# A change to a kernel

A Trainium2 kernel in Tile for eight cores. Each change is traced through the code before it is run; then its result is given, and at the end why.

## The inputs

From the reference program:

~~~python
D_MODEL = 1024
BATCH = 1
SEQ = 256
DEPTH = 2
ATTN_HEADS = 8
HEAD_DIM = 64
ATTN_WIDTH = ATTN_HEADS * HEAD_DIM
CONV_GROUPS = 8
CONV_WIDTH = D_MODEL - ATTN_WIDTH
CONV_KERNEL = 31
MIX_IN = 3 * ATTN_WIDTH + 2 * CONV_WIDTH
ROPE_THETA = 10000.0
MOBA_BLOCK = 256
MOBA_TOPK = 3
MOBA_Q_CHUNK = 32
PEER_HEADS = 8
PEER_NKEYS = 128
PEER_EXPERTS = PEER_NKEYS * PEER_NKEYS
PEER_QDIM = 256
PEER_HALF = PEER_QDIM // 2
PEER_TOPK = 16
PEER_TOK_CHUNK = 128
DEEPNORM_ALPHA = (2 * DEPTH) ** 0.25
DEEPNORM_BETA = (8 * DEPTH) ** -0.25
LN_EPS = 1e-5
kernel_name = "hymba_moba_conformer_peer_deepnorm"
_drawn_inputs = setup_float32
def setup_float32(seed: int = 0) -> dict:
    key = jax.random.key(0)
    ks = jax.random.split(key, 16)
    f32 = jnp.float32
    x = jax.random.normal(ks[0], (BATCH, SEQ, D_MODEL), f32)
    col_scale = jnp.concatenate([
        jnp.ones((2 * ATTN_WIDTH,), f32),
        jnp.full((ATTN_WIDTH,), DEEPNORM_BETA, f32),
        jnp.ones((2 * CONV_WIDTH,), f32)])
    w_in = jax.random.normal(ks[1], (DEPTH, D_MODEL, MIX_IN), f32) * D_MODEL ** -0.5 * col_scale
    conv_w = jax.random.normal(ks[2], (DEPTH, CONV_KERNEL, CONV_WIDTH), f32) * CONV_KERNEL ** -0.5
    conv_b = 0.01 * jax.random.normal(ks[3], (DEPTH, CONV_WIDTH), f32)
    conv_ln_g = 1.0 + 0.01 * jax.random.normal(ks[4], (DEPTH, CONV_WIDTH), f32)
    conv_ln_b = 0.01 * jax.random.normal(ks[5], (DEPTH, CONV_WIDTH), f32)
    w_out = jax.random.normal(ks[6], (DEPTH, D_MODEL, D_MODEL), f32) * D_MODEL ** -0.5 * DEEPNORM_BETA
    ln1_g = 1.0 + 0.01 * jax.random.normal(ks[7], (DEPTH, D_MODEL), f32)
    ln1_b = 0.01 * jax.random.normal(ks[8], (DEPTH, D_MODEL), f32)
    peer_wq = jax.random.normal(ks[9], (DEPTH, D_MODEL, PEER_HEADS * PEER_QDIM), f32) * D_MODEL ** -0.5
    peer_keys = jax.random.normal(ks[10], (DEPTH, PEER_HEADS, 2, PEER_NKEYS, PEER_HALF), f32) * PEER_HALF ** -0.5
    peer_u = jax.random.normal(ks[11], (DEPTH, PEER_EXPERTS, D_MODEL), f32) * D_MODEL ** -0.5
    peer_v = jax.random.normal(ks[12], (DEPTH, PEER_EXPERTS, D_MODEL), f32) * DEEPNORM_BETA
    ln2_g = 1.0 + 0.01 * jax.random.normal(ks[13], (DEPTH, D_MODEL), f32)
    ln2_b = 0.01 * jax.random.normal(ks[14], (DEPTH, D_MODEL), f32)
    return {"x": x, "w_in": w_in, "conv_w": conv_w, "conv_b": conv_b,
            "conv_ln_g": conv_ln_g, "conv_ln_b": conv_ln_b, "w_out": w_out,
            "ln1_g": ln1_g, "ln1_b": ln1_b, "peer_wq": peer_wq, "peer_keys": peer_keys,
            "peer_u": peer_u, "peer_v": peer_v, "ln2_g": ln2_g, "ln2_b": ln2_b}
def setup_float32(seed=0):
    import zlib
    import numpy as np
    out = dict(_drawn_inputs(seed))
    spreads = {}
    factors = {'conv_b': 2.841, 'conv_ln_g': 3.419, 'conv_ln_b': 3.476}
    for name, (base, spread) in spreads.items():
        noise = np.random.default_rng([zlib.crc32(name.encode()), seed]).standard_normal(out[name].shape)
        drawn = base * np.exp(spread * noise) if base else spread * noise
        out[name] = __import__('jax').numpy.asarray(drawn.astype(out[name].dtype))
    for name, factor in factors.items():
        out[name] = (out[name] * factor).astype(out[name].dtype)
    return out
def setup_inputs():
    return {k: jnp.asarray(v).astype(jnp.bfloat16) for k, v in setup_float32(0).items()}
~~~

## The kernel

This version passes the check below. Parts that the changes do not touch are left out, as marked.

~~~python
import contextlib
import numpy as np
import concourse.bass as bass
from concourse import mybir
from concourse.masks import make_causal_mask, make_identity
F32 = mybir.dt.float32
BF16 = mybir.dt.bfloat16
F16 = mybir.dt.float16
I32 = mybir.dt.int32
ALU = mybir.AluOpType
ACTF = mybir.ActivationFunctionType
AX = mybir.AxisListType
P = 128
NC = 8
T = 256
TL = 32
KD = 8
ALPHA = 4.0 ** 0.25
EPS = 1e-5
NEG = -3.0e38
CORES = ("core_a", "core_b", "hbm")
def input_shard_spec():
    return {
        "conv_w": (None, None, CORES),
        "conv_b": (None, CORES),
        "peer_wq": (None, None, CORES),
        "peer_keys": (None, CORES, None, None, None),
        "peer_u": (None, CORES, None),
        "peer_v": (None, CORES, None),
    }
def _rope_tables():
    pos = np.arange(T, dtype=np.float32)
    inv = np.power(np.float32(10000.0), -np.arange(0, 64, 2, dtype=np.float32) / np.float32(64))
    ang = pos[None, :] * inv[:, None]
    c, s = np.cos(ang), np.sin(ang)
    cos = np.concatenate([c, c], 0)
    sin = np.concatenate([-s, s], 0)
    tab = np.zeros((P, 2, T), np.float16)
    tab[:64, 0], tab[64:, 0] = cos * 0.125, cos
    tab[:64, 1], tab[64:, 1] = sin * 0.125, sin
    return tab
def kernel(tc, ins, outs):
    nc = tc.nc
    V, S, G, PE, SP = nc.vector, nc.scalar, nc.gpsimd, nc.tensor, nc.sync
# ... lines 45 to 47 left out
    SYNC = mybir.DependencyInfo(mybir.DependencyClass.Sync, mybir.DependencyReason.DATA)
    es = contextlib.ExitStack()
    with es:
        pool = lambda name, bufs: es.enter_context(tc.sbuf_pool(name=name, bufs=bufs))
        cst = pool("cst", 1)
        xch = pool("xch", 1)
        wk = pool("wk", 1)
        wk2 = pool("wk2", 2)
# ... lines 56 to 58 left out
        ps = es.enter_context(tc.psum_pool(name="ps", bufs=8))
        es.enter_context(tc.manual_schedule())
        cvd = xch.tile([P, 4, TL], F16, name="cvd")
        mxa = xch.tile([P, 4, TL], F16, name="mxa")
        x1d = xch.tile([P, NC, KD, TL], F16, name="x1d")
        tkd = [xch.tile([16, NC, 3, 16], BF16, name=f"tkd{j}") for j in range(2)]
        gd = [xch.tile([P, NC, 16, 16], BF16, name=f"gd{j}") for j in range(2)]
        yd = [xch.tile([P, 1024], BF16, name=f"yd{j}") for j in range(2)]
# ... lines 67 to 69 left out
        wo = wk.tile([P, NC, 1024], BF16, name="wo")
        x_sb = wk.tile([P, 2, 1024], BF16, name="x_sb", tag="gs0")
        SP.dma_start(out=x_sb[:, 0, :], in_=x_in[0, 0:P, :])
        S.dma_start(out=x_sb[:, 1, :], in_=x_in[0, P:2 * P, :])
        S.preload_act_table_set("natural_log_exp_and_others")
        cprm = cst.tile([64, 2, 64], BF16, name="cprm")
        S.dma_start(out=cprm[0:62, 0, :], in_=ins["conv_w"].rearrange("l t c -> (l t) c"))
        S.dma_start(out=cprm[62:64, 0, :], in_=ins["conv_b"][:, :])
        prm = cst.tile([80, P], BF16, name="prm")
# ... lines 79 to 84 left out
        def load_win(l):
            w = wk.tile([P, KD, 576], BF16, name="w_in_t")
            src = w_in[l].rearrange("(k p) c -> p k c", p=P)
            def one(j, c0):
                return lambda: SP.dma_start(out=w[:, :, c0:c0 + 64], in_=src[:, :, bass.ds(pid * 64 + 512 * j, 64)])
            return w, [one(j, c0) for j, c0 in ((4, 384), (3, 256), (0, 0), (1, 64), (2, 512))]
        def prep_win(w, part):
            if part == 0:
                V.tensor_copy(out=w[:, :, 448:512], in_=w[:, :, 384:448])
                V.tensor_copy(out=w[:, :, 320:384], in_=w[:, :, 256:320])
                return
            src = w[:, :, 0:128].rearrange("p k (g h d) -> p k g h d", g=2, h=2)
            dst = w[:, :, 128:256].rearrange("p k (g h d) -> p k g h d", g=2, h=2)
            for h in range(2):
                for g in range(2):
                    V.tensor_copy(out=dst[:, :, g, h, :], in_=src[:, :, g, 1 - h, :])
# ... lines 101 to 104 left out
        rope = cst.tile([P, 2, T], F16, name="rope")
        SP.dma_start(out=rope[:], in_=rope_d[:])
        LQ = []
        def fill(n, inst=None):
            for i in range(n):
                if not LQ:
                    return
                d = LQ.pop(0)()
                if i == 0 and inst is not None:
                    tc.add_manual_dep(d.ins, inst.ins.name, SYNC, reason="pace the prefetch")
        def q_wo(l):
            t = wo
            def one(h, q):
                return lambda: SP.dma_start(
                    out=t[:, 4 * (1 - h) + q, :],
                    in_=w_out[l, 512 * h:512 * h + 512, :].rearrange("(r q p) d -> q r p d", r=NC, q=4)[q])
            LQ.extend(one(h, q) for h in (1, 0) for q in range(4))
        wq_t, ky_t, us, vs = {}, {}, {0: [], 1: []}, {0: [], 1: []}
        def q_wq(l):
            wq_t[l] = t = wk.tile([P, KD, T], BF16, name="wq")
            ky_t[l] = ky = wk.tile([P, 2, P], BF16, name="ky")
            src = ins["peer_wq"][l].rearrange("(k p) c -> p k c", p=P)
            LQ.append(lambda: SP.dma_start(out=ky[:], in_=ins["peer_keys"][l, 0].rearrange("c k d -> k c d")))
            LQ.append(lambda: SP.dma_start(out=t[:, 0:4], in_=src[:, 0:4]))
            LQ.append(lambda: SP.dma_start(out=t[:, 4:8], in_=src[:, 4:8]))
        def q_u(l, a, b):
            def one(e):
                def f():
                    if l == 0 and e >= 8:
                        t = p_v.tile([P, 1024], BF16, name="vt")
                    else:
                        t = p_unat.tile([P, 1024], BF16, name="un")
                    us[l].append(t)
                    return SP.dma_start(out=t[:], in_=ins["peer_u"][l, e * P:(e + 1) * P, :])
                return f
            LQ.extend(one(e) for e in range(a, b))
        def q_v(l, a=0, b=16):
            def one(e):
                def f():
                    t = p_v.tile([P, 1024], BF16, name="vt")
                    vs[l].append(t)
                    return SP.dma_start(out=t[:], in_=ins["peer_v"][l, e * P:(e + 1) * P, :])
                return f
            LQ.extend(one(e) for e in range(a, b))
        q_wo(0)
        q_wq(0)
        q_u(0, 0, 16)
        fill(3)
        for i, n in enumerate(("ln1_g", "ln1_b", "ln2_g", "ln2_b")):
            SP.dma_start(out=prm[16 * i:16 * i + 16, :], in_=ins[n].rearrange("l (k c) -> (l k) c", c=P))
        fill(5)
        wsrc = cst.tile([P, 256], BF16, name="wsrc")
        V.memset(wsrc[:], 0.0)
        ident = cst.tile([P, P], BF16, name="ident")
        make_identity(nc, ident[:])
        cmask = cst.tile([P, P], BF16, name="cmask")
        make_causal_mask(nc, cmask[:], mask_val=-1e30)
        i2 = cst.tile([P, P], BF16, name="i2")
        G.tensor_copy(out=i2[:], in_=ident[:])
        G.tensor_copy(out=i2[0:64, 64:128], in_=ident[0:64, 0:64])
        G.tensor_copy(out=i2[64:128, 0:64], in_=ident[64:128, 64:128])
        ones_d = cst.tile([P, P], BF16, name="ones_d")
        G.memset(ones_d[:], 1.0 / 1024.0)
        ones_c = cst.tile([P, P], BF16, name="ones_c")
        G.memset(ones_c[:], 1.0 / 512.0)
        epst = cst.tile([P, 1], F32, name="epst")
        G.memset(epst[:], EPS)
        onet = cst.tile([P, 1], F32, name="onet")
        G.memset(onet[:], 1.0)
        U = wk.tile([P, 30 + T], F16, name="U")
        G.memset(U[:], 0.0)
        cc = es.enter_context(tc.collective(
            replica_groups=[list(range(8))],
            shared_outs=[cvd[:], mxa[:], x1d[:], tkd[0][:], tkd[1][:], gd[0][:], gd[1][:],
                         yd[0][:], yd[1][:]], sems=24))
        cpt = cst.tile([P, 64], F32, name="cpt")
        def build_w2(l):
            w2 = cst.tile([P, 16], BF16, name=f"w2_{l}")
            V.memset(w2[:], 0.0)
            V.tensor_copy(out=w2[0:64, 0:16], in_=cpt[0:64, 31 * l:31 * l + 31:2])
            V.tensor_copy(out=w2[64:128, 0:15], in_=cpt[64:128, 31 * l + 1:31 * l + 31:2])
            return w2
        def diag(eng, D, w2, a, b):
            eng.tensor_tensor(out=D[:, a:b], in0=i2[:].unsqueeze(1).to_broadcast([P, b - a, P]),
                              in1=w2[:, a:b].unsqueeze(2).to_broadcast([P, b - a, P]), op=ALU.mult)
        def warm(n, cols=256):
            if n:
                wt = ps.tile([P, 512], F32, name="wt", tag="ps")
                for _ in range(n):
                    PE.matmul(wt[:, 0:cols], lhsT=ident[:], rhs=wsrc[:, 0:cols], start=True, stop=True)
        xT0 = wk.tile([P, NC, KD, TL], BF16, name="xT0", tag="gs1")
        warm(11)
        V.tensor_copy(out=cprm[:, 1, :], in_=cprm[:, 0, :])
        tpx = [ps.tile([P, 2, T], BF16, name="tpx", tag="ps") for _ in range(4)]
        for a in range(2):
            for k in range(KD):
                PE.transpose(tpx[k // 2][:, k % 2, a * P:(a + 1) * P], x_sb[:, a, k * P:(k + 1) * P], ident[:])
            if a == 0:
                pt2 = ps.tile([P, 512], BF16, name="pt2", tag="ps")
# ... lines 204 to 212 left out
        V.tensor_copy(out=w0[:, :, 320:384], in_=w0[:, :, 256:320])
        D0 = cst.tile([P, 16, P], BF16, name="convD")
# ... lines 215 to 217 left out
        iota_k = cst.tile([P, P], I32, name="iota_k")
        G.iota(iota_k[:], pattern=[[1, P]], base=0, channel_multiplier=0)
        iota_2 = cst.tile([P, P, 2], BF16, name="iota_2")
        G.iota(iota_2[:], pattern=[[1, P], [0, 2]], base=0, channel_multiplier=0,
               allow_small_or_imprecise_dtypes=True)
        iota_i = cst.tile([P, 16, 16], BF16, name="iota_i")
# ... lines 224 to 226 left out
        io = cst.tile([P, 60], I32, name="io")
# ... lines 228 to 230 left out
        selM = cst.tile([P, 16], BF16, name="selM")
        prt = cst.tile([P, 80], F32, name="prt")
        ident_a = cst.tile([P, P], F16, name="ident_a")
        eyem = cst.tile([P, KD, 4], BF16, name="eyem")
        blk = cst.tile([64, 64], F32, name="blk")
        gts = []
        def load_g4():
            g4 = wk.tile([4, 512], BF16, name="g4", tag="wq")
            gts.append(g4)
            for i, n in enumerate(("ln2_g", "ln2_b")):
                d = SP.dma_start(out=g4[:, i * T:(i + 1) * T], in_=ins[n][1].rearrange("(a c) -> a c", c=T))
            return d
        def final_consts():
            G.tensor_scalar(out=ident_a[:], in0=ident[:], scalar1=ALPHA, scalar2=None, op0=ALU.mult)
            G.memset(eyem[:], 0.0)
            for a in range(4):
                G.memset(eyem[:, 2 * a:2 * a + 2, a:a + 1], 1.0)
            tb = wk.tile([64, 16], F32, name="tb")
            V.tensor_reduce(out=tb[:], in_=ident[0:64, 0:64].rearrange("p (t b) -> p t b", b=4), axis=AX.X, op=ALU.add)
            V.tensor_scalar(out=blk[:].rearrange("p (t b) -> p t b", b=4),
                            in0=tb[:].unsqueeze(2).to_broadcast([64, 16, 4]), scalar1=1.0 / 1024.0, scalar2=None, op0=ALU.mult)
            sel4 = wk.tile([4, 16, 4], BF16, name="sel4")
            V.tensor_copy(out=sel4[:], in_=ident[0:4, 0:4].unsqueeze(1).to_broadcast([4, 16, 4]))
            return sel4
        lnp = prt[:, 0:64].rearrange("p (a l k) -> p a l k", a=4, l=2)
        def late_params():
            pt = ps.tile([P, 512], BF16, name="pt", tag="ps")
            PE.transpose(pt[:, 0:80], prm[:], ident[0:80, 0:80])
            V.tensor_copy(out=prt[:], in_=pt[:, 0:80])
            with nc.allow_low_precision("sums of one nonzero term"):
                V.tensor_reduce(out=selM[:], in_=ident[:].rearrange("p (r t) -> p t r", r=NC), axis=AX.X, op=ALU.add)
        res = wk2.tile([P, KD, TL], F32, name="rn")
        def bc_t(ap, n):
            return ap.unsqueeze(1).to_broadcast([ap.shape[0], n, ap.shape[1]])
        def bc_k(ap, n, m=TL):
            return ap.unsqueeze(2).to_broadcast([ap.shape[0], n, m])
        def norm(x, st, g, b, out_t, n, nm, mid=None, m=TL, pl=None):
            pl = pl or wk
            xc = x[1]
            sm = pl.tile([P, m], F32, name="sm" + nm)
            V.tensor_copy(out=sm[:], in_=st[:, 0, :])
            yield
            msq = pl.tile([P, m], F32, name="msq" + nm)
            V.tensor_tensor(out=msq[:], in0=sm[:], in1=sm[:], op=ALU.mult)
            yield
            var = pl.tile([P, m], F32, name="var" + nm)
            V.tensor_tensor(out=var[:], in0=st[:, 1, :], in1=msq[:], op=ALU.subtract)
            lv = pl.tile([P, m], F32, name="lv" + nm)
            S.activation(out=lv[:], in_=var[:], func=ACTF.Ln, bias=epst[:, 0:1])
            rs = pl.tile([P, m], F32, name="rs" + nm)
            S.activation(out=rs[:], in_=lv[:], func=ACTF.Exp, scale=-0.5)
            yield
            V.tensor_tensor(out=xc[:], in0=x[0][:], in1=bc_t(sm[:], n), op=ALU.subtract)
            yield
            V.tensor_tensor(out=xc[:], in0=xc[:], in1=bc_k(g, n, m), op=ALU.mult)
            if mid:
                mid()
            yield
            V.tensor_tensor(out=xc[:], in0=xc[:], in1=bc_t(rs[:], n), op=ALU.mult)
            yield
            return V.tensor_tensor(out=out_t[:], in0=xc[:], in1=bc_k(b, n, m), op=ALU.add)
        def ln_a(h):
            hq = wk2.tile([P, 2, KD, 16], BF16, name="hq")
            S.activation(out=hq[:, 1], in_=h[:], func=ACTF.Square)
            V.tensor_copy(out=hq[:, 0], in_=h[:])
            return hq
        def ln_b(hq):
            st = ps.tile([P, 2, 16], F32, name="st", tag="ps")
            for k in range(KD):
                PE.matmul(st[:], lhsT=ones_d[:], rhs=hq[:, :, k, :], start=k == 0, stop=k == KD - 1)
            return st
        def ln_c(h, st, l, which, rn, send):
            xb = wk2.tile([P, KD, 16], F16, name="xb")
            x_i = yield from norm((h, h), st, lnp[:, 2 * which, l, :], lnp[:, 2 * which + 1, l, :], xb, KD, "d", m=16, pl=wk2)
            send(xb, x_i)
            yield
            G.tensor_tensor(out=rn, in0=h[:], in1=bc_k(lnp[:, 2 * which + 1, l, :], KD, 16), op=ALU.add)
        def run(*gens):
            gens = list(gens)
            while gens:
                for g in list(gens):
                    try:
                        next(g)
                    except StopIteration:
                        gens.remove(g)
        sem_i = [0]
        def exchange(dst, src, load=0, after=None, **kw):
            sem = cc.sems[sem_i[0]]
            sem_i[0] += 1
            inc = cc.remote_dma_broadcast_einops(dst, src, remote_sem=sem, **kw)
            cc.wait_inc(sem, inc, acquire=[dst])
            fill(load, after)
        uTs = {0: [], 1: []}
        pend = []
        def bgE(n=99, mode="AV"):
            for i in range(min(n, len(pend))):
                l, tp = pend.pop(0)
                uT = p_uT.tile([P, KD, P], BF16, name="uT")
                (S.copy if mode[i % len(mode)] == "A" else V.tensor_copy)(out=uT[:], in_=tp[:])
                uTs[l].append(uT)
        done_u = {0: 0, 1: 0}
        def bgT(l, n):
            for _ in range(n):
                e = done_u.get(l, 16)
                if e >= 16:
                    return
                done_u[l] += 1
                while len(us[l]) <= e:
                    fill(1)
                tp = ps.tile([P, KD, P], BF16, name="tpu", tag="ps")
                for k in range(KD):
                    PE.transpose(tp[:, k, :], us[l][e][:, k * P:(k + 1) * P], ident[:])
                pend.append((l, tp))
        wfs = {}
        def fold_t(l):
            wq, ky = wq_t[l], ky_t[l]
            tpk = ps.tile([P, 2, P], BF16, name="tpk", tag="ps")
            for hf in range(2):
                PE.transpose(tpk[:, hf, :], ky[:, hf, :], ident[:])
            tpq = []
            for hf in range(2):
                tp = ps.tile([P, 1024], BF16, name="tpq", tag="ps")
                for k in range(KD):
                    PE.transpose(tp[:, k * P:(k + 1) * P], wq[:, k, hf * P:(hf + 1) * P], ident[:])
                tpq.append(tp)
            return tpk, tpq
        def fold_e(tpk, tpq):
            kyT = wk.tile([P, 2, P], BF16, name="kyT")
            wqT = wk.tile([P, 2, 1024], BF16, name="wqT")
            V.tensor_copy(out=kyT[:], in_=tpk[:])
            S.copy(out=wqT[:, 0, :], in_=tpq[0][:])
            V.tensor_copy(out=wqT[:, 1, :], in_=tpq[1][:])
            return wqT, kyT
        late = []
        def fold_m(l, wqT, kyT, a=0, b=4, eng="AVAV"):
            if a == 0:
                wfs[l] = wk.tile([P, KD, T], F16, name="wf")
            for i in range(a, b):
                fp = ps.tile([P, 2, T], F32, name="fp", tag="ps")
                for kk in range(2):
                    k = 2 * i + kk
                    for hf in range(2):
                        PE.matmul(fp[:, kk, hf * P:(hf + 1) * P], lhsT=wqT[:, hf, k * P:(k + 1) * P],
                                  rhs=kyT[:, hf, :], start=True, stop=True)
                ev = lambda f=(S.copy if eng[i] == "A" else V.tensor_copy), i=i, fp=fp: f(
                    out=wfs[l][:, 2 * i:2 * i + 2, :], in_=fp[:])
                if eng[i] == "L":
                    late.append(ev)
                else:
                    ev()
        pjs = {}
        def proj_j(c0, j):
            if j == 0:
                pjs[c0] = ps.tile([P, T], F32, name="pj", tag="ps")
            o = pjs[c0][:].rearrange("p (r j t) -> p j r t", r=NC, j=2)[:, j]
            for k in range(KD):
                PE.matmul(o, lhsT=w[:, k, c0:c0 + P], rhs=xv[:, j, :, k, :], start=k == 0, stop=k == KD - 1)
        eg = wk.tile([P, T], F32, name="eg")
        def part(ap, j):
            return ap if j is None else ap.rearrange("p (r j t) -> p j r t", r=NC, j=2)[:, j]
        def gate_s(j, g_ps):
            e = part(eg[:], j)
            S.activation(out=e, in_=part(g_ps[:], j), func=ACTF.Exp, scale=-1.0)
            S.activation(out=e, in_=e, func=ACTF.Ln, bias=onet[:, 0:1])
            S.activation(out=e, in_=e, func=ACTF.Exp, scale=-1.0)
        def gate_u(j, a_ps):
            for p0, c0 in ((0, 30), (64, 29)):
                V.tensor_tensor(out=part(U[p0:p0 + 64, c0:c0 + T], j), in0=part(a_ps[p0:p0 + 64, :], j),
                                in1=part(eg[p0:p0 + 64, :], j), op=ALU.mult)
        def relay_j(xk, j):
            V.tensor_copy(out=xk[:].rearrange("p k (r j t) -> p j k r t", r=NC, j=2)[:, j],
                          in_=xv[:, j].rearrange("p r k t -> p k r t"))
        LD = dict(conv=4, attn=8, x1=(0, 12), tk=(5, 4), g=(7, 5), y=(6, 5), x2=(1, 7))
        w, D = w0, D0
        for l in range(2):
            nl = l + 1
            def proj(c0):
                if l:
                    proj_j(c0, 1)
                    return pjs[c0]
                t = ps.tile([P, T], F32, name="pj", tag="ps")
                for k in range(KD):
                    PE.matmul(t[:], lhsT=w[:, k, c0:c0 + P], rhs=xT0[:, :, k, :], start=k == 0, stop=k == KD - 1)
                return t
            g_ps = proj(384)
            gate_s(1, g_ps) if l else gate_s(None, g_ps)
            a_ps = proj(256)
            if l == 0:
                prep_win(w, 1)
                xk = wk.tile([P, KD, T], BF16, name="xk")
                for k in range(0, KD, 4):
                    V.tensor_copy(out=xk[:, k:k + 4, :].rearrange("p k (r t) -> p k r t", r=NC),
                                  in_=xT0[:, :, k:k + 4, :].rearrange("p r k t -> p k r t"))
            else:
                bgE(2, "VA")
            gate_u(1, a_ps) if l else gate_u(None, a_ps)
            if l == 1:
                relay_j(xk, 1)
            qk_ps = proj(0)
            r1 = wk.tile([P, T], F32, name="r1")
            V.tensor_tensor(out=r1[:], in0=qk_ps[:], in1=rope[:, 0, :], op=ALU.mult)
            sw_ps = proj(128)
            if l:
                bgT(1, 1)
            cv = ps.tile([P, T], F32, name="cv", tag="ps")
            for j in range(16):
                m_cv = PE.matmul(cv[:], lhsT=D[:, j, :], rhs=U[:, 2 * j:2 * j + T], start=j == 0, stop=j == 15)
            r2 = wk.tile([P, T], F32, name="r2")
            V.tensor_tensor(out=r2[:], in0=sw_ps[:], in1=rope[:, 1, :], op=ALU.mult)
            qk = wk.tile([P, T], BF16, name="qk")
            V.tensor_tensor(out=qk[:], in0=r1[:], in1=r2[:], op=ALU.add)
            kk_ = wk.tile([64, T], BF16, name="kk_")
            V.tensor_copy(out=kk_[:], in_=qk[64:128, :])
            bgE(1, "V")
            mixc = wk.tile([64, NC, TL], F16, name="mixc")
            c_i = S.activation(out=mixc[:].rearrange("p s t -> p (s t)"), in_=cv[0:64, :], func=ACTF.Identity,
                         bias=cpt[0:64, 62 + l:63 + l])
            exchange(cvd[:], mixc[:], LD["conv"] if l == 0 else 3, c_i, rearrange="R (q p) S c -> S (R p) q c", sizes=dict(q=4, p=16))
            pe_t, ss_t = [], []
            for a in range(2):
                n = P * (a + 1)
                s_ps = ps.tile([P, T], F32, name="s_ps", tag="ps")
                PE.matmul(s_ps[:, 0:n], lhsT=qk[0:64, a * P:(a + 1) * P], rhs=kk_[:, 0:n], start=True, stop=False)
                PE.matmul(s_ps[:, n - P:n], lhsT=ident[:], rhs=cmask[:], start=False, stop=True)
                nmx = wk2.tile([P, 1], F32, name="nmx")
                V.tensor_reduce(out=nmx[:], in_=s_ps[:, 0:n], axis=AX.X, op=ALU.max, negate=True)
                pe_ = wk2.tile([P, T], BF16, name="pe_")
                ssum = wk2.tile([P, 1], F32, name="ssum")
                S.activation(out=pe_[:, 0:n], in_=s_ps[:, 0:n], func=ACTF.Exp, bias=nmx[:, 0:1], accum_out=ssum[:, 0:1])
                pe_t.append(pe_)
                ss_t.append(ssum)
            v_sb = wk.tile([P, 2, 64], BF16, name="v_sb")
            vp = ps.tile([P, 2, 64], F32, name="vps", tag="ps")
            for a in range(2):
                for k in range(KD):
                    PE.matmul(vp[:, a, :], lhsT=xk[:, k, a * P:(a + 1) * P], rhs=w[:, k, 512:576],
                              start=k == 0, stop=k == KD - 1)
            if l:
                bgT(1, 1)
            else:
                late_params()
            ptps = ps.tile([P, 2, T], BF16, name="ptps", tag="ps")
            pT = wk.tile([P, 2, T], BF16, name="pT", tag="r1")
            for a in range(2):
                n = P * (a + 1)
                rin = wk2.tile([P, 1], F32, name="rin")
                V.reciprocal(out=rin[:], in_=ss_t[a][:])
                V.tensor_scalar(out=pe_t[a][:, 0:n], in0=pe_t[a][:, 0:n], scalar1=rin[:, 0:1], scalar2=None, op0=ALU.mult)
                if a == 0:
                    V.tensor_copy(out=v_sb[:], in_=vp[:])
                else:
                    csq = wk.tile([P, 4, TL], BF16, name="csq")
                    S.activation(out=csq[:], in_=cvd[:], func=ACTF.Square)
                    st = ps.tile([P, 2, TL], F32, name="stc", tag="ps")
                    for r in range(4):
                        PE.matmul(st[:, 0, :], lhsT=ones_c[:], rhs=cvd[:, r, :], start=r == 0, stop=r == 3)
                    for r in range(4):
                        PE.matmul(st[:, 1, :], lhsT=ones_c[:], rhs=csq[:, r, :], start=r == 0, stop=r == 3)
                for b in range(a + 1):
                    PE.transpose(ptps[:, b, a * P:(a + 1) * P], pe_t[a][:, b * P:(b + 1) * P], ident[:])
                if a == 0:
                    V.tensor_copy(out=pT[:, 0, 0:P], in_=ptps[:, 0, 0:P])
            cn = wk.tile([P, 4, TL], F32, name="cn", tag="r2")
            cnorm = norm((cvd, cn), st, prt[:, 64 + 4 * l:68 + 4 * l], prt[:, 72 + 4 * l:76 + 4 * l], cn, 4, "c",
                         mid=lambda: send_attn())
            next(cnorm)
            next(cnorm)
            V.tensor_copy(out=pT[:, :, P:T], in_=ptps[:, :, P:T])
            o_ps = ps.tile([64, T], F32, name="o_ps", tag="ps")
            PE.matmul(o_ps[:, 0:T], lhsT=v_sb[:, 0], rhs=pT[:, 0, :], start=True, stop=False)
            PE.matmul(o_ps[:, P:T], lhsT=v_sb[:, 1], rhs=pT[:, 1, P:T], start=False, stop=True)
            def send_attn():
                mixa = wk.tile([64, NC, TL], F16, name="mixa")
                a_i = V.tensor_copy(out=mixa[:].rearrange("p s t -> p (s t)"), in_=o_ps[:])
                exchange(mxa[:], mixa[:], LD["attn"] if l == 0 else 7, a_i, rearrange="R (q p) S c -> S (R p) q c", sizes=dict(q=4, p=16))
            if l == 0:
                fold = fold_t(0)
            else:
                bgT(1, 3)
            mxc = wk.tile([P, 4, TL], F16, name="mxc")
            run(cnorm)
            ce = wk.tile([P, 4, TL], F32, name="ce")
            S.activation(out=ce[:], in_=cn[:], func=ACTF.Exp, scale=-1.0)
            S.activation(out=ce[:], in_=ce[:], func=ACTF.Ln, bias=onet[:, 0:1])
            S.activation(out=ce[:], in_=ce[:], func=ACTF.Exp, scale=-1.0)
            V.tensor_tensor(out=mxc[:], in0=cn[:], in1=ce[:], op=ALU.mult)
            if l == 0:
                V.tensor_copy(out=res[:], in_=xT0[:, bass.ds(vpid, 1), :, :].rearrange("p o k t -> p (o k) t"))
# ... lines 519 to 522 left out
            op = ps.tile([P, KD, TL], F32, name="op", tag="ps")
            for d in range(KD):
                for r in range(8):
                    m_o = PE.matmul(op[:, d, :], lhsT=wo[:, r, d * P:(d + 1) * P],
                                    rhs=mxc[:, r, :] if r < 4 else mxa[:, r - 4, :], start=r == 0, stop=r == 7)
            bgT(l, 1)
            hs = []
            for j in range(2):
                h = wk2.tile([P, KD, 16], F32, name="h2", tag="sk")
                V.scalar_tensor_tensor(out=h[:], in0=res[:, :, 16 * j:16 * j + 16], scalar=ALPHA,
                                       in1=op[:, :, 16 * j:16 * j + 16], op0=ALU.mult, op1=ALU.add)
                hs.append(h)
            hs = [(h, ln_a(h)) for h in hs]
            bgE(1, "A")
            sts = [ln_b(hs[j][1]) for j in range(2)]
            res = wk2.tile([P, KD, TL], F32, name="rn")
            lns = [ln_c(hs[j][0], sts[j], l, 0, res[:, :, 16 * j:16 * j + 16],
                        lambda xb, x_i, j=j: exchange(xv[:, j], xb[:], LD["x1"][j], x_i, repeat="R p k t -> S p R k t"))
                   for j in range(2)]
            if l == 0:
# ... lines 543 to 550 left out
                q_v(1, 8, 16)
                LQ.append(load_g4)
            for j in (0, 0, 1, 0, 1, 0, 1, 0, 1, 0, 1, 0, 1, 1):
                next(lns[j])
            run(*lns)
            if l == 0:
# ... lines 557 to 561 left out
                D = cst.tile([P, 16, P], BF16, name="convD")
                diag(G, D, w2_1, 0, 16)
            else:
                bgT(1, 5)
                bgE(mode="VAAAAAAA")
            x1k = wk.tile([P, 2, KD, NC, 16], F16, name="x1k", tag="xk")
# ... lines 568 to 571 left out
            H = wk.tile([P, 16, T], BF16, name="H")
            hps = []
            gelu_q = []
            hold_gelu = [True]
            def hmm(e, j0, n):
                if e % 2 == 0 and j0 == 0:
                    hps.append(ps.tile([P, 2, T], F32, name="hp", tag="ps"))
                hp = hps[e // 2]
                for k in range(KD):
                    PE.matmul(hp[:, e % 2, 128 * j0:128 * (j0 + n)], lhsT=uTs[l][e][:, k, :], rhs=xm[:, 8 * j0:8 * (j0 + n), k, :],
                              start=k == 0, stop=k == KD - 1)
                if e % 2 and j0 + n == 2:
                    gelu_q.append((hp, e - 1))
# ... lines 585 to 599 left out
            def flush_gelu():
                while gelu_q:
                    hp, e = gelu_q.pop(0)
                    S.activation(out=H[:, e:e + 2, :], in_=hp[:], func=ACTF.Gelu)
            sps = []
            for j in range(2):
                for e in range(2):
                    hmm(e, j, 1)
                sp = ps.tile([P, 2, P], F32, name="sp", tag="ps")
# ... lines 609 to 615 left out
            def topk(j):
                sk = wk2.tile([P, 2, P], F32, name="sk")
# ... lines 618 to 621 left out
                M = wk2.tile([P, 2, 16], F32, name="M")
                sk2 = wk2.tile([P, 2, P], F32, name="sk2")
# ... lines 624 to 632 left out
                cb = wk2.tile([P, 60], F32, name="cb")
# ... lines 634 to 642 left out
                ti = wk2.tile([P, 2, 16], I32, name="ti")
                V.tensor_scalar(out=ti[:], in0=M[:].bitcast(I32), scalar1=127, scalar2=None, op0=ALU.bitwise_and)
                tibx = wk2.tile([P, 2, 16, 16], BF16, name="tibx")
                G.tensor_copy(out=tibx[:], in_=ti[:].unsqueeze(3).to_broadcast([P, 2, 16, 16]))
                yield
                B = wk2.tile([P, 16], F32, name="B")
                cb2 = wk2.tile([P, 60], F32, name="cb2")
# ... lines 650 to 652 left out
                nb0 = wk2.tile([P, 1], F32, name="nb0")
# ... lines 654 to 657 left out
                ge = wk2.tile([P, 16], F32, name="ge")
                zs = wk2.tile([P, 1], F32, name="zs")
                S.activation(out=ge[:], in_=B[:], func=ACTF.Exp, bias=nb0[:, 0:1], accum_out=zs[:, 0:1])
                ab = wk2.tile([P, 2, 16], I32, name="ab")
# ... lines 662 to 665 left out
                abb = wk2.tile([P, 2, 16], BF16, name="abb")
                V.tensor_copy(out=abb[:], in_=ab[:])
                yield
                eq = wk2.tile([P, 2, 16, 16], BF16, name="eq")
# ... lines 670 to 673 left out
                rz = wk2.tile([P, 1], F32, name="rz")
                V.reciprocal(out=rz[:], in_=zs[:])
                yield
                tk = wk2.tile([P, 3, 16], BF16, name="tk")
# ... lines 678 to 683 left out
            def gather_a(j):
                tsrc = wk2.tile([16, 3, NC, 16], BF16, name="tsrc")
                r = V.tensor_copy(out=tsrc[:], in_=tkd[j][:].rearrange("p r q k -> p q r k"))
                tq = ps.tile([P, 3, 16], BF16, name="tq", tag="ps")
                for q in range(3):
                    PE.transpose(tq[:, q, :], tsrc[:, q].rearrange("p r k -> p (r k)"), ident[0:16, 0:16])
                tqs.append(tq)
            def gather_b(j):
                qT = wk2.tile([P, 3, 16], BF16, name="qT")
                V.tensor_copy(out=qT[:], in_=tqs[j][:])
                qvs.append(qT[:].rearrange("p q (b t) -> p q b t", t=2))
                gsl.append(wk.tile([P, NC, 16, 16], BF16, name="gs", tag=f"gs{j}"))
            ohs = {}
            def oh_v(j, c, eng=V):
                shp = [P, 4, P, 2]
                io2 = iota_2[:].unsqueeze(1).to_broadcast(shp)
                bq = lambda q: qvs[j][:, q, 4 * c:4 * c + 4, :].unsqueeze(2).to_broadcast(shp)
                ohb = wk2.tile([P, 4, P, 2], BF16, name="ohb")
                oha = wk2.tile([P, 4, P, 2], BF16, name="oha")
                V.tensor_tensor(out=oha[:], in0=io2, in1=bq(0), op=ALU.is_equal)
                V.tensor_tensor(out=ohb[:], in0=io2, in1=bq(1), op=ALU.is_equal)
                eng.tensor_tensor(out=oha[:], in0=oha[:], in1=bq(2), op=ALU.mult)
                ohs[j, c] = oha, ohb
            def oh_p(j, c):
                oha, ohb = ohs[j, c]
                for hf in range(2):
                    gp = ps.tile([P, 4, P], F32, name="gp", tag="ps")
                    for t in range(4):
                        b, u = 2 * hf + t // 2, t % 2
                        PE.matmul(gp[:, t, :], lhsT=ohb[:, b, :, u], rhs=oha[:, b, :, u], start=True, stop=True)
                    t0 = 8 * c + 4 * hf
                    g_i[0] = S.copy(out=gsl[j][:, :, :, t0:t0 + 4].rearrange("p s i t -> p t (s i)"), in_=gp[:])
            def send_g(j):
                exchange(gd[j][:], gsl[j][:], LD["g"][j], g_i[0], rearrange="R p S i t -> S p R i t")
# ... lines 718 to 731 left out
            def run_h(i):
                while e_next[0] < steps[i]:
                    he(e_next[0])
                    e_next[0] += 1
# ... lines 736 to 752 left out
            def gate(j):
                gh = wk.tile([P, 16, P], BF16, name="gh", tag=("wqT", "xk")[j])
                for q in range(4):
                    v = V.tensor_tensor(
                        out=gh[:, 4 * q:4 * q + 4, :].rearrange("p i (r t) -> p i r t", r=NC),
                        in0=H[:, 4 * q:4 * q + 4, 128 * j:128 * j + 128].rearrange("p i (r t) -> p i r t", r=NC),
                        in1=gd[j][:, :, 4 * q:4 * q + 4, :].rearrange("p r i t -> p i r t"), op=ALU.mult)
                ghs.append(gh)
            def g1():
                oh_p(1, 1)
                send_g(1)
                gate(1)
            gate(0)
            y0_hooks = {(0, 2): lambda: oh_p(1, 0), (0, 4): g1}
            def ymm(j, hooks={}):
                gh = ghs[j]
                segs = ((0, 512), (512, 512)) if j == 0 else ((0, 512), (512, 256), (768, 256))
                yp = [ps.tile([P, n], F32, name="yp", tag="ps") for _, n in segs]
                order = [(e, i) for e in range(16) for i in range(2)] if j == 0 else [(e, i) for i in range(3) for e in range(16)]
                ys = wk2.tile([P, 1024], BF16, name="ys")
# ... lines 773 to 782 left out
            if l == 0:
                res2 = wk2.tile([P, KD, TL], F32, name="rn")
                hs = {}
                def ln2_a(j, after=lambda: None):
                    yr = ps.tile([P, KD, 16], F32, name="yr", tag="ps")
                    for k in range(KD):
                        PE.matmul(yr[:, k, :], lhsT=yd[j][:, k * P:(k + 1) * P], rhs=selM[:], start=True, stop=True)
                    h = wk2.tile([P, KD, 16], F32, name="h2", tag="sk")
                    V.scalar_tensor_tensor(out=h[:], in0=res[:, :, 16 * j:16 * j + 16], scalar=ALPHA, in1=yr[:],
                                           op0=ALU.mult, op1=ALU.add)
                    hs[j] = (h, ln_a(h))
                    after()
                def ln2_b(j, after=None):
                    h, sqhb = hs[j]
                    st = ln_b(sqhb)
                    if after:
                        after()
                    run(ln_c(h, st, l, 1, res2[:, :, 16 * j:16 * j + 16], lambda xb, x_i: exchange(
                        xv[:, j], xb[:], LD["x2"][j], x_i, repeat="R p k t -> S p R k t")))
# ... lines 802 to 812 left out
                xk = wk.tile([P, KD, T], F16, name="xk")
                def early():
                    fold_m(1, *fold, 2, 4, "AVAL")
                    for c0 in (384, 256, 0, 128):
                        proj_j(c0, 0)
                    bgT(1, 2)
# ... lines 819 to 824 left out
            else:
                sel4 = final_consts()
                shp = [P, KD, 16, 4]
                selP = p_unat.tile([P, 1024], BF16, name="un")
# ... lines 829 to 832 left out
                for j in range(2):
                    t = p_unat.tile([P, 1024], BF16, name="un")
# ... lines 835 to 844 left out
                gp_ = ps.tile([64, 512], F32, name="gbp", tag="ps")
                PE.matmul(gp_[:], lhsT=sel4[:].rearrange("q t b -> q (t b)"), rhs=gts[0][:], start=True, stop=True)
                gbP = wk.tile([64, 512], BF16, name="gbP", tag="r1")
                S.copy(out=gbP[:], in_=gp_[:])
                hTs, fos = [], []
                def res_mm(j):
                    hT = ps.tile([64, T], F32, name="hT", tag="ps")
                    for k in range(KD):
                        c = k % 2 * P
                        PE.matmul(hT[:, c:c + P], lhsT=resP[j][:, 64 * k:64 * k + 64], rhs=ident_a[:], start=k == 0, stop=False)
                    hTs.append(hT)
                def y_mm(j):
                    for a in range(4):
                        PE.matmul(hTs[j][:], lhsT=selP[:, 64 * a:64 * a + 64], rhs=yd[j][:, a * T:(a + 1) * T],
                                  start=False, stop=a == 3)
                    s2 = wk2.tile([64, 2], F32, name="s2")
                    junk = wk2.tile([64, T], F32, name="junk", tag="sk2")
                    S.activation(out=junk[:], in_=hTs[j][:], func=ACTF.Square, accum_out=s2[:, 1:2])
                    return s2
                def red(j, s2):
                    V.tensor_reduce(out=s2[:, 0:1], in_=hTs[j][:], axis=AX.X, op=ALU.add)
                    sf = ps.tile([64, 2], F32, name="sf", tag="ps")
                    PE.matmul(sf[:], lhsT=blk[:], rhs=s2[:], start=True, stop=True)
                    return sf
                def stat(sf):
                    mn = wk2.tile([64, 1], F32, name="mn")
                    V.tensor_copy(out=mn[:], in_=sf[:, 0:1])
                    vr = wk2.tile([64, 1], F32, name="vr")
                    V.scalar_tensor_tensor(out=vr[:], in0=mn[:], scalar=mn[:, 0:1], in1=sf[:, 1:2],
                                           op0=ALU.mult, op1=ALU.subtract)
                    S.activation(out=vr[:], in_=vr[:], func=ACTF.Ln, bias=epst[0:64, 0:1], scale=-1.0)
                    rs = wk2.tile([64, 1], F32, name="rsf")
                    S.activation(out=rs[:], in_=vr[:], func=ACTF.Exp, scale=-0.5)
                    return mn, rs
                def apply_a(j, mn):
                    xn = wk2.tile([64, T], F32, name="xn", tag="sk")
                    V.scalar_tensor_tensor(out=xn[:], in0=hTs[j][:], scalar=mn[:, 0:1], in1=gbP[:, 0:T],
                                           op0=ALU.subtract, op1=ALU.mult)
                    return xn
                def apply_b(j, xn, rs):
                    fo = wk2.tile([64, T], BF16, name="fo", tag="pe_")
                    V.scalar_tensor_tensor(out=fo[:], in0=xn[:], scalar=rs[:, 0:1], in1=gbP[:, T:2 * T],
                                           op0=ALU.mult, op1=ALU.add)
                    exchange(fin[64 * j:64 * j + 64], fo[:], repeat="R p c -> S p R c")
                    (SP, S)[j].dma_start(
                        out=out[0].rearrange("(r j t) (a c) -> j (t a) r c", r=NC, j=2, c=T)[j], in_=fin[64 * j:64 * j + 64])
# ... lines 891 to 903 left out
~~~

## The check

Each version is built for the chip and then run in the instruction-level simulator with its race detector on. The run must end, and the outputs must be finite and agree with the reference within bounds. A version can fail by a data race, a semaphore race, a deadlock, NaN or inf, wrong values, a read of memory that it has not written, or a refusal by the build. The simulator fills memory that was never written with NaN and refuses most reads of bytes that still belong to an earlier tile. Tile gives a tile its slot at its first write; tiles of one tag take their slots in the order in which the code first writes them, while other ready work may be reordered; a deadlock over slots is found when the kernel is built. The race detector takes semaphore waits and drains, with what follows from them, as order. Queue order serves between TensorE's matmuls and transposes, except in the row-tile case below; on another engine it does not order a compute instruction's write after an earlier compute instruction's read, whatever the distance. It also counts as data races, when nothing orders them, two engines on one PSUM bank and 32-partition quadrant, reads included; two matmuls from different row tiles of one tiling mode into one bank and quadrant; and two Pool instructions in which different Q7 cores both read or both write the same 16 partitions, the cores being counted from each operand's start partition. A wait on an engine's compute instruction covers its earlier compute instructions. Most reads of SBUF or PSUM bytes last written under another tensor's name are refused, padding included.

## Change 1, to the kernel above

~~~diff
--- before.py
+++ after.py
@@ -152,7 +152,7 @@
         fill(3)
         for i, n in enumerate(("ln1_g", "ln1_b", "ln2_g", "ln2_b")):
             SP.dma_start(out=prm[16 * i:16 * i + 16, :], in_=ins[n].rearrange("l (k c) -> (l k) c", c=P))
-        fill(5)
+        fill(4)
         wsrc = cst.tile([P, 256], BF16, name="wsrc")
         V.memset(wsrc[:], 0.0)
         ident = cst.tile([P, P], BF16, name="ident")
@@ -165,6 +165,8 @@
         G.tensor_copy(out=i2[64:128, 0:64], in_=ident[64:128, 64:128])
         ones_d = cst.tile([P, P], BF16, name="ones_d")
         G.memset(ones_d[:], 1.0 / 1024.0)
+        ones_1 = cst.tile([P, 64], BF16, name="ones_1")
+        G.memset(ones_1[:], 1.0)
         ones_c = cst.tile([P, P], BF16, name="ones_c")
         G.memset(ones_c[:], 1.0 / 512.0)
         epst = cst.tile([P, 1], F32, name="epst")
@@ -267,11 +269,8 @@
         def norm(x, st, g, b, out_t, n, nm, mid=None, m=TL, pl=None):
             pl = pl or wk
             xc = x[1]
-            sm = pl.tile([P, m], F32, name="sm" + nm)
-            V.tensor_copy(out=sm[:], in_=st[:, 0, :])
-            yield
             msq = pl.tile([P, m], F32, name="msq" + nm)
-            V.tensor_tensor(out=msq[:], in0=sm[:], in1=sm[:], op=ALU.mult)
+            S.activation(out=msq[:], in_=st[:, 0, :], func=ACTF.Square)
             yield
             var = pl.tile([P, m], F32, name="var" + nm)
             V.tensor_tensor(out=var[:], in0=st[:, 1, :], in1=msq[:], op=ALU.subtract)
@@ -280,7 +279,7 @@
             rs = pl.tile([P, m], F32, name="rs" + nm)
             S.activation(out=rs[:], in_=lv[:], func=ACTF.Exp, scale=-0.5)
             yield
-            V.tensor_tensor(out=xc[:], in0=x[0][:], in1=bc_t(sm[:], n), op=ALU.subtract)
+            V.tensor_tensor(out=xc[:], in0=x[0][:], in1=bc_t(st[:, 0, :], n), op=ALU.subtract)
             yield
             V.tensor_tensor(out=xc[:], in0=xc[:], in1=bc_k(g, n, m), op=ALU.mult)
             if mid:
@@ -400,7 +399,7 @@
         def relay_j(xk, j):
             V.tensor_copy(out=xk[:].rearrange("p k (r j t) -> p j k r t", r=NC, j=2)[:, j],
                           in_=xv[:, j].rearrange("p r k t -> p k r t"))
-        LD = dict(conv=4, attn=8, x1=(0, 12), tk=(5, 4), g=(7, 5), y=(6, 5), x2=(1, 7))
+        LD = dict(conv=5, attn=8, x1=(0, 12), tk=(5, 4), g=(7, 5), y=(6, 5), x2=(1, 7))
         w, D = w0, D0
         for l in range(2):
             nl = l + 1
@@ -446,7 +445,7 @@
             c_i = S.activation(out=mixc[:].rearrange("p s t -> p (s t)"), in_=cv[0:64, :], func=ACTF.Identity,
                          bias=cpt[0:64, 62 + l:63 + l])
             exchange(cvd[:], mixc[:], LD["conv"] if l == 0 else 3, c_i, rearrange="R (q p) S c -> S (R p) q c", sizes=dict(q=4, p=16))
-            pe_t, ss_t = [], []
+            pe_t = []
             for a in range(2):
                 n = P * (a + 1)
                 s_ps = ps.tile([P, T], F32, name="s_ps", tag="ps")
@@ -455,10 +454,8 @@
                 nmx = wk2.tile([P, 1], F32, name="nmx")
                 V.tensor_reduce(out=nmx[:], in_=s_ps[:, 0:n], axis=AX.X, op=ALU.max, negate=True)
                 pe_ = wk2.tile([P, T], BF16, name="pe_")
-                ssum = wk2.tile([P, 1], F32, name="ssum")
-                S.activation(out=pe_[:, 0:n], in_=s_ps[:, 0:n], func=ACTF.Exp, bias=nmx[:, 0:1], accum_out=ssum[:, 0:1])
+                S.activation(out=pe_[:, 0:n], in_=s_ps[:, 0:n], func=ACTF.Exp, bias=nmx[:, 0:1])
                 pe_t.append(pe_)
-                ss_t.append(ssum)
             v_sb = wk.tile([P, 2, 64], BF16, name="v_sb")
             vp = ps.tile([P, 2, 64], F32, name="vps", tag="ps")
             for a in range(2):
@@ -471,37 +468,33 @@
                 late_params()
             ptps = ps.tile([P, 2, T], BF16, name="ptps", tag="ps")
             pT = wk.tile([P, 2, T], BF16, name="pT", tag="r1")
+            csq = wk.tile([P, 4, TL], BF16, name="csq")
+            S.activation(out=csq[:], in_=cvd[:], func=ACTF.Square)
+            V.tensor_copy(out=v_sb[:], in_=vp[:])
             for a in range(2):
-                n = P * (a + 1)
-                rin = wk2.tile([P, 1], F32, name="rin")
-                V.reciprocal(out=rin[:], in_=ss_t[a][:])
-                V.tensor_scalar(out=pe_t[a][:, 0:n], in0=pe_t[a][:, 0:n], scalar1=rin[:, 0:1], scalar2=None, op0=ALU.mult)
-                if a == 0:
-                    V.tensor_copy(out=v_sb[:], in_=vp[:])
-                else:
-                    csq = wk.tile([P, 4, TL], BF16, name="csq")
-                    S.activation(out=csq[:], in_=cvd[:], func=ACTF.Square)
-                    st = ps.tile([P, 2, TL], F32, name="stc", tag="ps")
-                    for r in range(4):
-                        PE.matmul(st[:, 0, :], lhsT=ones_c[:], rhs=cvd[:, r, :], start=r == 0, stop=r == 3)
-                    for r in range(4):
-                        PE.matmul(st[:, 1, :], lhsT=ones_c[:], rhs=csq[:, r, :], start=r == 0, stop=r == 3)
                 for b in range(a + 1):
                     PE.transpose(ptps[:, b, a * P:(a + 1) * P], pe_t[a][:, b * P:(b + 1) * P], ident[:])
                 if a == 0:
                     V.tensor_copy(out=pT[:, 0, 0:P], in_=ptps[:, 0, 0:P])
+            st = ps.tile([P, 2, TL], F32, name="stc", tag="ps")
+            for r in range(4):
+                PE.matmul(st[:, 0, :], lhsT=ones_c[:], rhs=cvd[:, r, :], start=r == 0, stop=r == 3)
+            for r in range(4):
+                PE.matmul(st[:, 1, :], lhsT=ones_c[:], rhs=csq[:, r, :], start=r == 0, stop=r == 3)
+            V.tensor_copy(out=pT[:, :, P:T], in_=ptps[:, :, P:T])
             cn = wk.tile([P, 4, TL], F32, name="cn", tag="r2")
             cnorm = norm((cvd, cn), st, prt[:, 64 + 4 * l:68 + 4 * l], prt[:, 72 + 4 * l:76 + 4 * l], cn, 4, "c",
                          mid=lambda: send_attn())
-            next(cnorm)
-            next(cnorm)
-            V.tensor_copy(out=pT[:, :, P:T], in_=ptps[:, :, P:T])
+            z_ps = ps.tile([64, T], F32, name="z_ps", tag="ps")
             o_ps = ps.tile([64, T], F32, name="o_ps", tag="ps")
-            PE.matmul(o_ps[:, 0:T], lhsT=v_sb[:, 0], rhs=pT[:, 0, :], start=True, stop=False)
-            PE.matmul(o_ps[:, P:T], lhsT=v_sb[:, 1], rhs=pT[:, 1, P:T], start=False, stop=True)
+            for t, lt in ((z_ps, (ones_1[:], ones_1[:])), (o_ps, (v_sb[:, 0], v_sb[:, 1]))):
+                PE.matmul(t[:, 0:T], lhsT=lt[0], rhs=pT[:, 0, :], start=True, stop=False)
+                PE.matmul(t[:, P:T], lhsT=lt[1], rhs=pT[:, 1, P:T], start=False, stop=True)
+            rz_ = wk.tile([64, T], F32, name="rz_")
             def send_attn():
                 mixa = wk.tile([64, NC, TL], F16, name="mixa")
-                a_i = V.tensor_copy(out=mixa[:].rearrange("p s t -> p (s t)"), in_=o_ps[:])
+                V.reciprocal(out=rz_[:], in_=z_ps[:])
+                a_i = V.tensor_tensor(out=mixa[:].rearrange("p s t -> p (s t)"), in0=o_ps[:], in1=rz_[:], op=ALU.mult)
                 exchange(mxa[:], mixa[:], LD["attn"] if l == 0 else 7, a_i, rearrange="R (q p) S c -> S (R p) q c", sizes=dict(q=4, p=16))
             if l == 0:
                 fold = fold_t(0)
@@ -509,6 +502,10 @@
                 bgT(1, 3)
             mxc = wk.tile([P, 4, TL], F16, name="mxc")
             run(cnorm)
+            op = ps.tile([P, KD, TL], F32, name="op", tag="ps")
+            for d in range(KD):
+                for r in range(4, 8):
+                    PE.matmul(op[:, d, :], lhsT=wo[:, r, d * P:(d + 1) * P], rhs=mxa[:, r - 4, :], start=d == 0 and r == 4, stop=False)
             ce = wk.tile([P, 4, TL], F32, name="ce")
             S.activation(out=ce[:], in_=cn[:], func=ACTF.Exp, scale=-1.0)
             S.activation(out=ce[:], in_=ce[:], func=ACTF.Ln, bias=onet[:, 0:1])
@@ -520,11 +517,9 @@
             bgE(3, "AVA")
             if l == 0:
                 bgT(0, 1)
-            op = ps.tile([P, KD, TL], F32, name="op", tag="ps")
             for d in range(KD):
-                for r in range(8):
-                    m_o = PE.matmul(op[:, d, :], lhsT=wo[:, r, d * P:(d + 1) * P],
-                                    rhs=mxc[:, r, :] if r < 4 else mxa[:, r - 4, :], start=r == 0, stop=r == 7)
+                for r in range(4):
+                    PE.matmul(op[:, d, :], lhsT=wo[:, r, d * P:(d + 1) * P], rhs=mxc[:, r, :], start=False, stop=d == KD - 1 and r == 3)
             bgT(l, 1)
             hs = []
             for j in range(2):
@@ -550,7 +545,7 @@
                 q_u(1, 8, 16)
                 q_v(1, 8, 16)
                 LQ.append(load_g4)
-            for j in (0, 0, 1, 0, 1, 0, 1, 0, 1, 0, 1, 0, 1, 1):
+            for j in (0, 1, 0, 0, 1, 0, 1, 0, 1, 0, 1, 1):
                 next(lns[j])
             run(*lns)
             if l == 0:
~~~

### Trace

1. Hunks in order.
- `fill(5)` becomes `fill(4)`: one prefetch fewer before the constants.
- `ones_1`, a [P,64] BF16 constant in `cst`, is written by `G.memset`.
- `norm` drops `sm`. ACT squares `st[:, 0, :]` into `msq`, and the subtraction takes its mean from PSUM. There is one yield fewer.
- `LD["conv"]` goes from 4 to 5.
- `ssum`, `ss_t` and `accum_out` go.
- The softmax scaling goes. `csq`, `v_sb` and the conv statistics move, and the two early `next(cnorm)` calls go.
- `z_ps` is a new [64,T] F32 tile under tag `ps`; `rz_` is a new [64,T] F32 tile in `wk`. `mixa` becomes `o_ps * rz_`.
- `op` is allocated earlier, with r=4..7 first and r=0..3 later. The name `m_o` goes.
- The `lns` order has 12 entries instead of 14.

2. Prefetch count. `LQ` begins with 8 `wo` pieces, then `ky` and two `wq` halves (11 entries), then the `u` tiles. On the printed lines, the old code had popped 3+5=8 before the loop and 12 after the conv exchange. The new code pops 3+4=7, then 5, again 12. `fold_t(0)` reads `wq` and `ky` before `send_attn` does its own fill, so entries 8 to 10 must be queued by the conv exchange; they are. The piece that moves is h=0, q=3, which is `wo[:, 7]`. It is queued at the conv exchange and first read in the r=7 matmul, later in the code. Its added dependency is on `c_i`, an ACT instruction that needs nothing from that DMA. No read precedes its load.

3. `ones_1`. `G.memset(ones_1[:], 1.0)` fills all 128 partitions and 64 columns before the loop. Its Pool neighbours write `ones_d` and `ones_c`, which are other tiles. As lhsT, [128,64] against rhs [128,256] gives [64,256], the shape of `z_ps`. The operand is legal and written.

4. `norm` operands. Does any Vector instruction now take two PSUM tensors? The Trainium skill's PSUM page says the second would read as zeros. `var` takes `st[:, 1, :]` and `msq` (SBUF). The subtraction takes `x[0]`, which is `cvd` or `h` (both SBUF), and `st[:, 0, :]`. Each has one PSUM input, so no.

5. Bank sharing on `st`. ACT reads `st` for `msq`, and Vector reads the same bank and quadrants for `var`. `var` needs `msq`, so ACT's read is complete first. The later Vector subtraction follows too, and the intervening ACT `Ln` and `Exp` read only SBUF. The two `lns` generators use separate `ps` tiles, which are separate banks. No pair on `st` is unordered. The variance is E[x²] minus mean², with the square taken in fp32, so the arithmetic is unchanged.

6. Yield count. `norm` now yields after `msq`, `rs`, subtraction, gain and `rs` multiply: 5. `ln_c` adds one after `send`: 6. In `(0,1,0,0,1,0,1,0,1,0,1,1)` j=0 stands at positions 0,2,3,5,7,9 and j=1 at 1,4,6,8,10,11: six each. No `next` meets StopIteration, and the final Pool additions run in `run(*lns)`. j=0 sends at position 9 and j=1 at position 11, so the semaphore numbering order stays as it was. `cnorm` has no leading `next` now, and `run(cnorm)` completes it; `mid` is called once.

7. Softmax. `pe_t[a]` now holds exp(s - max), at most 1, in BF16. `pT[:, 0, 0:P]` comes from a=0, and `pT[:, :, P:T]` from a=1. `pT[:, 1, 0:P]` is never written, and never read: the second matmul of each group takes `pT[:, 1, P:T]`. For queries 0..127 z sums keys 0..127; for 128..255 it sums both blocks. The division is per query column, and all 64 rows of `z_ps` hold the same sum. The max term keeps z near 1 or above, so the reciprocal is finite.

8. PSUM order in `ptps`. Formerly the a=1 transposes waited for a Vector scaling queued after the `pT[:, 0, 0:P]` copy. That wait has gone with the block. Can PE now write `ptps` while Vector copies the first quarter out? Both are accesses to the one tile, and Tile serializes any same-bank pair of two engines within a tensor, so the a=1 transposes get a wait on the copy. The copy itself needs only a=0. The race closes on that tracking.

9. `z_ps` and `o_ps`. Each group opens with `start=True` on [0:T], then accumulates on [P:T]. They are separate `ps` tiles, so one start does not clear the other's bits. `z_ps` is first written before `o_ps`, matching creation order. `V.reciprocal` reads z; the multiply reads `o_ps` (PSUM) and `rz_` (SBUF): one PSUM input, F16 output to SBUF. `rz_` is written before it is read. In layer 1 it is a new tile of the same tag, first written after the old one's release.

10. `op` accumulation. [P,8,32] F32 is 1024 bytes, one bank. Only d=0, r=4 has `start`. The Trainium skill's PSUM page has that matmul clear the bank's bits over the written quadrants, here all four. At d=0, r=5 bits are set in columns 0..31, so it adds. At d=3, r=4 the bits of columns 96..127 are clear, so it overwrites, then r=5..7 add. At d=7 the same holds. The second pass, d=0..7 and r=0..3, finds set bits and adds. Transposes in between go to other tiles, hence other banks. Each d collects all eight r exactly once. The last matmul carries stop, before Vector reads.

11. Reads of `mxa`. The first pass stands after `run(cnorm)`, which calls `send_attn` and so `cc.wait_inc(..., acquire=[mxa[:]])`. The PE read thus follows the acquire in code. Layer 1's remote rewrite comes after other cores have received this core's x1 and x2 data, which depend on `op`. The earlier read only widens that margin.

12. Slots under tag `ps`. Can `op` wait for a slot that only `op` frees? In layer 0 the holders going into `run(cnorm)` are `st`, `z_ps`, `o_ps`, `tpk` and two `tpq`. The first three are released by Vector and ACT work inside `run(cnorm)`, none of which reads `op`. `fold_e` empties the fold tiles independently of `op`; its call is not printed. In layer 1 `bgT` adds 1, 1 and 3 against `bgE` 2 and 1; with two pending at entry that is 4, plus `op` 5, below 8. The entry count is partly left out, but `bgE(3, "AVA")` also runs without needing `op`. No cycle is seen. `mxa` needs the peers' `o_ps`, which precedes their `op` on PE.

13. SBUF tags. `csq` has its own tag. `pT` follows `r1`'s last read at the `qk` addition, and `cn` follows `r2`'s. Growth is about 1 KiB for `rz_` plus 128 bytes for `ones_1`, less the removed small tiles; the total cannot be formed because pool sizes are left out.

14. Removed names. `sm`, `ss_t`, `rin` and `m_o` have no remaining printed use. An unseen use of `m_o` cannot be excluded from the printed lines, and no printed line points to one.

15. Weighing. No fault is established. The riskiest new access is the second, start-free pass into `op` after the bank-wide clear. It closes on `start=d == 0 and r == 4` being the first matmul in that bank, with every later column overwritten once and then added to. Next is the lost Vector wait on `ptps`, closed by Tile's same-bank tracking. The forecast is a pass, with small doubt for left-out lines and space.

Verdict before the run: it passes the check (chance of passing: 84 in 100).

### Result

The version passed the check.

## Why change 1 passed

A near version read memory that it had not written, or went out of bounds:

~~~text
concourse.bass_interp.WorkerFailure: Worker process crashed during simulation: 1 (exit code 1), 2 (exit code 1), 3 (exit code 1), 4 (exit code 1), 5 (exit code 1), 6 (exit code 1), 7 (exit code 1), 8 (exit code 1)
Worker 1 raised RuntimeError: Attempt to read data for sbuf tensor mxa_121 (id: 7) accessed memory that's uninitialized
(The other workers' errors are in this exception's `raised`, and on stderr.)
~~~

From that version to this one:

~~~diff
--- before.py
+++ after.py
@@ -501,10 +501,10 @@
             else:
                 bgT(1, 3)
+            mxc = wk.tile([P, 4, TL], F16, name="mxc")
+            run(cnorm)
             op = ps.tile([P, KD, TL], F32, name="op", tag="ps")
             for d in range(KD):
                 for r in range(4, 8):
-                    PE.matmul(op[:, d, :], lhsT=wo[:, r, d * P:(d + 1) * P], rhs=mxa[:, r - 4, :], start=r == 4, stop=False)
-            mxc = wk.tile([P, 4, TL], F16, name="mxc")
-            run(cnorm)
+                    PE.matmul(op[:, d, :], lhsT=wo[:, r, d * P:(d + 1) * P], rhs=mxa[:, r - 4, :], start=d == 0 and r == 4, stop=False)
             ce = wk.tile([P, 4, TL], F32, name="ce")
             S.activation(out=ce[:], in_=cn[:], func=ACTF.Exp, scale=-1.0)
@@ -520,5 +520,5 @@
             for d in range(KD):
                 for r in range(4):
-                    PE.matmul(op[:, d, :], lhsT=wo[:, r, d * P:(d + 1) * P], rhs=mxc[:, r, :], start=False, stop=r == 3)
+                    PE.matmul(op[:, d, :], lhsT=wo[:, r, d * P:(d + 1) * P], rhs=mxc[:, r, :], start=False, stop=d == KD - 1 and r == 3)
             bgT(l, 1)
             hs = []
~~~

The change moves half of the `op` sum ahead of the conv tail, so `rhs=mxa[:, r - 4, :]` is read sooner. That read is safe only if it is traced after `exchange(mxa[:], mxa[:], ...)`, whose `cc.wait_inc(sem, inc, acquire=[dst])` executes nothing by itself: it makes this core's later reads and writes of `mxa` wait for the count. The exchange sits in `send_attn`, reached through `mid=lambda: send_attn()`, so only when `run(cnorm)` advances the generator past the gain multiply. In this version `run(cnorm)` stands before the `op` matmuls, and they wait.

The near version issued the r=4..7 matmuls before `run(cnorm)`. In layer 0 nothing had yet sent or acquired `mxa`, and the message names it: "sbuf tensor mxa_121 ... uninitialized". The rule about `acquire` is a settled fact of the tools; the order of calls is in the code.

The second risk is the split accumulation. With `start=r == 4` in each of eight column groups, every later start would clear the bank's bits (PSUM page), so on a chip the second pass would overwrite the earlier groups' attention halves. `start=d == 0 and r == 4` clears once. The near run stopped before showing that fault: not run.

On a chip. No chip run of this version is shown, and a pass in the simulator leaves that open.

The trace in hindsight. The forecast was right. Step 11 decided it: it ties the early `mxa` read to the acquire inside `run(cnorm)`; step 10 closes the bank-wide clear. The pass settles the doubts over `ptps` in step 8, slots in step 12, space in step 13 and an unseen `m_o` in step 14. Steps 12, 13 and 14 rested partly on left-out lines, which step 12 says of the `fold_e` call and the entry count.

To carry over. When matmuls that read an exchanged buffer are moved earlier, find where the exchange is actually called, here inside a generator's `mid` hook, and check that the read is traced after its `acquire`. When the sums of column groups in one bank, over the same quadrants, are each split over two passes, allow one start only, on the first matmul.
